# A change to a kernel

A Trainium2 kernel in raw Bass. Each change is traced through the code before it is run; then its result is given, and at the end why.

## The inputs

From the reference program:

~~~python
D_MODEL = 1024
BATCH = 1
SEQ = 256
DEPTH = 2
DEC_BATCH = 8
DEC_SEQ = 1
PAST_LEN = 256
PAGE_SIZE = 128
F32 = jnp.float32
EPS = 1e-6
POOL_WIDTH = D_MODEL // 4
POOL_GROUPS = 4
POOL_GROUP_WIDTH = POOL_WIDTH // POOL_GROUPS
POOL_WINDOWS = (2, 4, 8, 16)
POOL_PREV = max(POOL_WINDOWS) - 1
DIFF_HEADS = 4
DIFF_HEAD_DIM = D_MODEL // 16
DIFF_V_DIM = 2 * DIFF_HEAD_DIM
QK_WIDTH = DIFF_HEADS * 2 * DIFF_HEAD_DIM
ATTN_WIDTH = DIFF_HEADS * DIFF_V_DIM
Q_BLOCK = 128
SSM_WIDTH = D_MODEL // 4
SSM_GROUP_CH = 16
SSM_GROUPS = SSM_WIDTH // SSM_GROUP_CH
SSM_STATE = 64
DT_MIN = 0.001
DT_MAX = 0.1
IN_WIDTH = POOL_WIDTH + 2 * QK_WIDTH + ATTN_WIDTH + SSM_WIDTH
MIX_WIDTH = POOL_WIDTH + ATTN_WIDTH + SSM_WIDTH
NUM_BUCKETS = 32
MAX_EXACT = NUM_BUCKETS // 2
MAX_DISTANCE = 128
N_EXPERTS = 64
TOP_K = 8
N_EXPERT_GROUPS = 8
TOPK_GROUPS = 4
D_EXPERT = D_MODEL // 4
D_SHARED = D_EXPERT
ROUTED_SCALE = 2.5
kernel_name = 'hybrid_pool_diffattn_s5_moe_step'
~~~

The reference program's inputs, by name, type and shape:

~~~text
x_prompt: float32 [1, 256, 1024]
x_sample: float32 [8, 1, 1024]
cache_k: float32 [21, 2, 128, 4, 128]
cache_v: float32 [21, 2, 128, 4, 128]
state_pool: float32 [8, 2, 15, 256]
state_ssm_re: float32 [8, 2, 16, 64]
state_ssm_im: float32 [8, 2, 16, 64]
page_table: int32 [8, 2]
c_prompt: float32 [1, 1024]
c_sample: float32 [8, 1024]
rel_bias: float32 [32, 4]
w_ada: float32 [2, 1024, 6144]
b_ada: float32 [2, 6144]
norm1_g: float32 [2, 1024]
norm2_g: float32 [2, 1024]
final_g: float32 [1024]
w_in: float32 [2, 1024, 2048]
w_out: float32 [2, 1024, 1024]
pool_w: float32 [2, 4, 64, 64]
pool_scale: float32 [2, 256]
lam_q1: float32 [2, 64]
lam_k1: float32 [2, 64]
lam_q2: float32 [2, 64]
lam_k2: float32 [2, 64]
subln_g: float32 [2, 128]
ssm_a_re: float32 [2, 16, 64]
ssm_a_im: float32 [2, 16, 64]
ssm_log_dt: float32 [2, 16]
ssm_b_re: float32 [2, 16, 64, 16]
ssm_b_im: float32 [2, 16, 64, 16]
ssm_c_re: float32 [2, 16, 16, 64]
ssm_c_im: float32 [2, 16, 16, 64]
ssm_d: float32 [2, 256]
glu_w: float32 [2, 256, 256]
glu_b: float32 [2, 256]
router_w: float32 [2, 1024, 64]
router_bias: float32 [2, 64]
exp_w_gate: float32 [2, 64, 1024, 256]
exp_w_up: float32 [2, 64, 1024, 256]
exp_w_down: float32 [2, 64, 256, 1024]
shared_w_gate: float32 [2, 1024, 256]
shared_w_up: float32 [2, 1024, 256]
shared_w_down: float32 [2, 256, 1024]
~~~

## The kernel

This version passes the check below. Parts that the changes do not touch are left out, as marked.

~~~python
import math
import numpy as np
import concourse.bass as bass
# ... lines 4 to 10 stand in the diff
AX = mybir.AxisListType
P = 128
D = 1024
KD = D // P
DEPTH = 2
NP_ = 256
NS = 8
T = NP_ + NS
# ... lines 19 to 25 left out
PROJ = IN_W // P
SG, SN, SCH = 16, 64, 16
SC = SG * SN // P
PAST, PAGE = 256, 128
PAGES = PAST // PAGE
ROWS = NS * HEADS * 2
NE, TOPK, NG, TOPG = 64, 8, 8, 4
# ... lines 33 to 35 left out
SEG = 2048
ADA_SEGS, IN_SEGS, OUT_SEGS = 6 * D // 256, IN_W // 256, D // 256
WIDE_ADA, WIDE_IN = ADA_SEGS // 2, IN_SEGS // 2
WIDE_OUT = WIDE_ADA + WIDE_IN
WIDE_SHARED = WIDE_OUT + 1
WIDE_FILLS = WIDE_SHARED + 1
NARROW_SHARED = OUT_SEGS - 1
# ... lines 43 to 58 stand in the diff
TWO_PI_B = 2 * math.pi - 6.28125
R_BADA, R_N1, R_N2, R_PS, R_SD, R_GB, R_SUB, R_AR, R_AI = 0, 48, 56, 64, 66, 68, 70, 71, 79
# ... lines 61 to 65 left out
K_HALF = K_T + NP_
K_LOW = K_HALF + 2
# ... lines 68 to 73 left out
K_ONE = K_LAM + 2 * DEPTH
K_BEFORE = K_ONE + P
K_FIRST = K_BEFORE + P
# ... lines 77 to 83 stand in the diff
    t = np.arange(NP_)
    for half in range(4):
        rows = slice(64 * (half % 2), 64 * (half % 2) + 64)
        cols = slice(K_INV + NP_ * (half // 2), K_INV + NP_ * (half // 2) + NP_)
# ... lines 88 to 91 left out
    low = np.arange(NG)[None, :] < np.arange(NG)[:, None]
# ... lines 93 to 105 left out
        c[:, K_LAM + 2 * l + 1] = 1.0 - init
    c[:, K_ONE:K_ONE + P] = 1.0
# ... lines 108 to 119 stand in the diff
        self.sem, self.per_layer, self.first = sem, per_layer, first
    def by(self, layer, k):
        return layer * self.per_layer + self.first + k
    def parts(self):
# ... lines 124 to 126 left out
        self.eng, self.sem, self.made = eng, sem, 0
# ... lines 128 to 135 left out
def program(nc, a, out):
# ... lines 137 to 144 left out
    def placed(name, of, first, shape, dt):
        return nc.alloc_sbuf_tensor_at(name, shape, dt, offset=places[of] + 4 * first)
    def sem(name):
        return keep(nc.semaphore(name))
    def sig(name, per_layer):
        return Signal(sem(name), per_layer)
    cst = sb("cst", [P, K_END])
    xT = sb("xT", [P, KD, T])
    hT = sb("hT", [P, KD, T])
    projT = sb("projT", [P, PROJ, T])
    mixT = sb("mixT", [P, KD, T])
    wide = sb("wide", [P, 2, 2, SEG])
    narrow = sb("narrow", [P, 2, SEG])
    vbuf = sb("vbuf", [P, 4, PAGES, 512])
    kbuf = sb("kbuf", [P, 2, PAGES, 512])
    sinT = sb("sinT", [P, SC, NP_])
    cosT = sb("cosT", [P, SC, NP_])
    oT = sb("oT", [P, HEADS, T])
    rowsP = sb("rowsP", [P, 4, 512])
    biasT = sb("biasT", [P, HEADS, NP_])
    biasS = sb("biasS", [ROWS, PAST + 1])
    scratch = sb("scratch", [P, 4224])
# ... lines 167 to 174 left out
    bbT = sb("bbT", [P, 2, 2, P])
# ... lines 176 to 198 left out
    sm = sb("sm", [P, 64])
# ... lines 200 to 214 left out
    ps = keep(nc.psum_tensor("ps", [P, 8, 512], F32))
    skew = nc.dram_tensor("skew", (HEADS * P * BUCKET_COLS,), F32, kind="Internal").ap()
    hrows = nc.dram_tensor("hrows", (T, D), F32, kind="Internal").ap()
    yrows_k = nc.dram_tensor("yrows_k", (T * TOPK, D), F32, kind="Internal").ap()
# ... lines 219 to 221 left out
    half = cst[:, K_HALF:K_HALF + 2]
# ... lines 223 to 251 left out
    act_sh = scratch[:, 0:2 * T].rearrange("p (f t) -> p f t", f=2)
    scT = scratch[0:NE, 2 * T:3 * T]
    PICK = 3 * T
    pick_b = scratch[:, PICK:PICK + 3 * TOPK * BLOCKS].rearrange("p (t k b) -> p t k b", t=3, k=TOPK)
# ... lines 256 to 278 stand in the diff
    idx_w = placed("idx_w", "prodm", 0, [P, SPARE], U32)
    gk = placed("gk", "prodm", SPARE, [P, 3, TOPK], F32)
    gsel = placed("gsel", "qk", 0, [NS * TOPK, NS], F32)
    gflat = placed("gflat", "qk", NS, [NS * TOPK, 1], F32)
    shared_p = rowsP[:, :, :].rearrange("p a b -> p (a b)").rearrange("p (c t) -> p c t", c=KD)
    shared_s = i0t[:, 0]
    ysum = [placed("ysum0", "cosT", 0, [P, D], F32), placed("ysum1", "rowsP", D, [P, D], F32)]
# ... lines 286 to 293 stand in the diff
    spares = cflat[:, 384:448]
    spare_row = cflat[:, 448:512]
    o8, b8, p8 = (cflat[:, 512 + 24 * n:536 + 24 * n].rearrange("p (t k) -> p t k", t=3) for n in range(3))
    idx_f = cflat[:, 592:592 + BLOCKS]
    biased = cflat[:, 800:992].rearrange("p (t e) -> p t e", t=3)
    masked = cflat[:, 992:1184].rearrange("p (t e) -> p t e", t=3)
# ... lines 300 to 306 stand in the diff
    start_zeroed = sem("start_zeroed")
    start_copied_v = sem("start_copied_v")
# ... lines 309 to 312 left out
    wide_free, wide_loaded = sem("wide_free"), [sem("wide_loaded0"), sem("wide_loaded1")]
# ... lines 314 to 329 left out
    ada_late = sig("ada_late", WIDE_ADA - ADA_FIRST)
# ... lines 331 to 365 left out
    attn_mixed = sig("attn_mixed", 1)
# ... lines 367 to 375 left out
    st_ready, y_ready, ssm_mixed = sig("ssm_vector", 3).parts()
    st_turned, glu_made = sig("ssm_tensor", 2).parts()
    st_copied = sig("st_copied", 1)
    out_made = sig("out_made", KD)
# ... lines 380 to 386 left out
    table_made = sig("table_made", 3)
    rows_ready = sig("rows_ready", 1)
    spare_ready = sig("spare_ready", 1)
# ... lines 390 to 394 left out
    sh_made = sig("sh_made", 2)
    sh_silu = sig("sh_silu", 1)
    sh_act = sig("sh_act", 1)
    sh_down = sig("sh_down", KD)
    sh_copied = sig("sh_copied", KD)
# ... lines 400 to 420 stand in the diff
    gsel_ready = sig("gsel_ready", 1)
    moe_turned = sig("moe_turned", KD)
# ... lines 423 to 427 left out
    last = {k: sem("last_" + k) for k in ("turned", "copied")}
    vlink, alink, plink = sem("vector_link"), sem("scalar_link"), sem("pool_link")
    layer_stores = Signal(stores, 16 * N_STORE)
# ... lines 431 to 445 stand in the diff
    def narrow_at(layer, f):
        return narrow_loaded[f % 2], 16 * (layer * (NARROW_FILLS // 2) + f // 2 + 1)
    @block.sync
    def _(sp):
# ... lines 450 to 453 left out
        def load(sem_, dst, src):
            sp.dma_start(dst, src, allow_slow_non_contiguous=True).then_inc(sem_, 16)
        def load_parameters(layer):
            sp.wait_ge(start_zeroed, 1)
            sp.wait_ge(params_free, layer + 1)
            n0 = [0]
            def par(dst, src):
                n0[0] += 1
                load(params_loaded.sem, dst, src)
# ... lines 463 to 494 left out
        def wide_fill(layer, f):
# ... lines 496 to 502 left out
            sp.wait_ge(wide_free, layer * WIDE_FILLS + f + 1)
            for j in range(2):
                sp.dma_start(seg(wide[:, f % 2, j]), columns(w, s + j)).then_inc(wide_loaded[f % 2], 16)
# ... lines 506 to 513 left out
        sp.sem_inc(wide_free, 2)
        sp.sem_inc(narrow_free, 2)
        for layer in range(DEPTH):
# ... lines 517 to 521 left out
            sp.wait_ge(wide_free, layer * WIDE_FILLS + WIDE_OUT + 1)
# ... lines 523 to 525 left out
            for f in range(NARROW_SHARED):
                sp.wait_ge(narrow_free, layer * NARROW_FILLS + f + 1)
                sp.dma_start(seg(narrow[:, f % 2]), columns(wout, f + 1)).then_inc(narrow_loaded[f % 2], 16)
            sp.wait_ge(wide_free, layer * WIDE_FILLS + WIDE_SHARED + 1)
            for j, name in enumerate(("shared_w_gate", "shared_w_up")):
                sp.dma_start(seg(wide[:, 1, j]), a[name][layer].rearrange("(k p) n -> p k n", p=P)).then_inc(wide_loaded[1], 16)
# ... lines 532 to 571 stand in the diff
                for t in range(2):
                    sp.dma_start(ypart[t][g // 2][:, 2 * (g % 2):2 * (g % 2) + 2, :],
                                 ytok_k[P * t:P * t + P, 2 * g:2 * g + 2, :]).then_inc(y_loaded[g].sem, 16)
            sp.dma_start(ysam[:, :], yrows_k[TOPK * NP_:TOPK * T, :]).then_inc(ysam_loaded.sem, 16)
        yrows = projT[:, :, :].rearrange("p a b -> p (a b)")[:, 0:3 * D].rearrange("p (a b) -> p a b", a=3)
        for t in range(3):
            sp.wait_ge(last["copied"], 2 * t + 2)
            dst, n = (out["y_prompt"][0, P * t:P * t + P, :], P) if t < 2 else (out["y_sample"][:, 0, :], NS)
            sp.dma_start(dst, yrows[0:n, t, :]).then_inc(y_stored, 16)
        sp.wait_ge(y_stored, 48)
    @block.gpsimd
    def _(pool):
        gp = nc.gpsimd
        def load(sem_, dst, src):
            pool.dma_start(dst, src, allow_slow_non_contiguous=True).then_inc(sem_, 16)
        chain = Links(pool, plink)
# ... lines 588 to 610 left out
        for layer in range(DEPTH):
# ... lines 612 to 649 left out
            def store(dst, src):
                st[0] += 1
                pool.dma_start(dst, src, allow_slow_non_contiguous=True).then_inc(stores, 16)
# ... lines 653 to 681 left out
            for t in range(3):
                n = P if t < 2 else NS
                pool.wait_ge(htok_copied.sem, htok_copied.by(layer, 2 * t + 2))
# ... lines 685 to 696 stand in the diff
                                        bass.IndirectOffsetOnAxis(ap=idx_w[:, o:o + 1], axis=0),
# ... lines 698 to 714 stand in the diff
                if n == 9:
# ... lines 716 to 729 stand in the diff
    def _(pe):
        mm = nc.tensor.matmul
        def turn(dst, src, n):
            return nc.tensor.transpose(dst, src, ident[0:n, 0:n])
# ... lines 734 to 752 left out
        mm(ps[0:ROWS, 2, 0:PAST + 1], relbs[:, :, :, :].rearrange("p a b c -> p (a b c)"),
           cst[0:32, K_BKT:K_BKT + PAST + 1], start=True, stop=True).then_inc(start_ready, 1)
        def sum_squares(bank, done):
            for k in range(KD):
                ins = mm(ps[:, bank, 0:T], ones, hT[:, k, :], start=k == 0, stop=k == KD - 1)
            ins.then_inc(done, 1)
        pe.wait_ge(start_vector, 2)
        for layer in range(DEPTH):
            def W(s, k=1):
                pe.wait_ge(s.sem, s.by(layer, k))
# ... lines 763 to 937 left out
            for p in range(SC // 2):
# ... lines 939 to 950 left out
                for j in range(2):
                    c = 2 * p + j
                    cols = slice(32 * (c % 4), 32 * (c % 4) + 32)
                    for r in range(2):
                        ins = mm(ps[cols, 4 + c // 4, 0:T], cT[:, r, c // 4, cols], hs[:, r, j, :],
                                 start=r == 0, stop=r == 1, skip_group_check=True,
                                 tile_position=(0, 32 * (c % 4)))
# ... lines 958 to 1028 left out
            for f in range(4):
# ... lines 1030 to 1032 left out
                if f == 1:
                    ins.then_inc(sh_made.sem, 1)
            ins.then_inc(sh_made.sem, 1)
            W(chosen_ready)
            before = cst[:, K_BEFORE:K_BEFORE + P]
            for t in range(4):
                dst = ps[:, 6, NE * t:NE * t + NE]
# ... lines 1040 to 1048 left out
            for c in range(KD):
# ... lines 1050 to 1053 left out
                ins.then_inc(sh_down.sem, 1)
            for t in range(3):
                n = P if t < 2 else NS
                W(picks_ready, t + 1)
                for k in range(TOPK):
                    ins = mm(ps[:, 6, 256:256 + BLOCKS], pick_a[t % 2][0:n, k, :], pick_b[0:n, t, k, :],
                             start=t + k == 0, stop=(t, k) == (2, TOPK - 1), skip_group_check=True)
# ... lines 1061 to 1101 stand in the diff
                if n + 1 < NSTEP:
                    turn_x(n + 1)
# ... lines 1104 to 1119 left out
        pe.wait_ge(squares.sem, squares.by(DEPTH, 1))
        sum_squares(0, sumsq.sem)
        pe.wait_ge(h_ready.sem, h_ready.by(DEPTH, 2))
# ... lines 1123 to 1129 left out
    def _(se):
        act_ = nc.scalar.activation
        chain = Links(se, alink)
        se.wait_ge(start_loaded, 16 * 8)
        act_(xrows[0:NC, 3, :], xrows[0:NC, 3, :], ACT.Silu).then_inc(start_silu, 1)
        for h in range(HEADS):
            se.wait_ge(start_ready, KD + h + 1)
            act_(skews[:, h, 0:PAST + 1], ps[:, 4 + h, 0:PAST + 1], ACT.Copy).then_inc(start_copied_a, 1)
        se.wait_ge(skew_moved, 16)
        se.wait_ge(start_vector, 2)
        quarter = sm[:, 0:1]
        for layer in range(DEPTH):
            def W(s, k=1):
                se.wait_ge(s.sem, s.by(layer, k))
            def ada_copy(q, bank):
# ... lines 1145 to 1147 left out
                dst = (modrow if q < ADA_FIRST else modrow_late)[:, q % 2, :]
# ... lines 1149 to 1223 left out
            for n in range(2 * HEADS):
# ... lines 1225 to 1230 left out
                if n % 2 == 1:
                    ada_copy(ADA_FIRST + 2 + h, 5)
                    W(pv_made, h + 1)
                    act_(oT[:, h, 0:NP_], ps[:, 4, 0:NP_], ACT.Copy).then_inc(pv_copied.sem, 1)
# ... lines 1235 to 1237 left out
            act_(osq, oT[:, :, :], ACT.Square).then_inc(o_squared.sem, 1)
            W(o_var)
            act_(osd, osd, ACT.Sqrt).then_inc(o_sd.sem, 1)
            for c in range(2):
                W(pool_made, c + 1)
                act_(mixT[:, c, :], ps[:, 6 + c, 0:T], ACT.Copy, scale=pT[:, R_PS + c:R_PS + c + 1]).then_inc(pool_mixed.sem, 1)
# ... lines 1244 to 1248 left out
            act_(strow[:, 1, :], ps[:, 1, 0:P], ACT.Copy).then_inc(st_copied.sem, 1)
            W(o_normed)
            act_(mixT[:, 2:6, :], osd, ACT.Copy, scale=sm[:, 7:8]).then_inc(attn_mixed.sem, 1)
# ... lines 1252 to 1258 left out
            W(pool_prompt)
            act_(hT[:, :, :], xT[:, :, :], ACT.Square).then_inc(squares.sem, 1)
# ... lines 1261 to 1278 stand in the diff
                n = P if t < 2 else NS
                for g in range(2):
# ... lines 1281 to 1287 stand in the diff
            for c in range(KD):
                W(sh_down, c + 1)
# ... lines 1290 to 1309 stand in the diff
        act_(rstd[:, :], rstd[:, :], ACT.Sqrt).then_inc(sd_ready.sem, 1)
        yrows = projT[:, :, :].rearrange("p a b -> p (a b)")[:, 0:3 * D].rearrange("p (a b) -> p a b", a=3)
        for t in range(3):
            n = P if t < 2 else NS
            se.wait_ge(last["turned"], t + 1)
            for g in range(2):
                act_(yrows[0:n, t, 512 * g:512 * g + 512], ps[0:n, 1 + 2 * t + g, :], ACT.Copy).then_inc(last["copied"], 1)
    @block.vector
    def _(dve):
        v = nc.vector
        ts, tt, stt, cp = v.tensor_scalar, v.tensor_tensor, v.scalar_tensor_tensor, v.tensor_copy
        chain = Links(dve, vlink)
# ... lines 1322 to 1327 left out
        for k in range(KD):
            dve.wait_ge(start_ready, k + 1)
            cp(xT[:, k, :], ps[:, k % 4, 0:T]).then_inc(start_copied_v, 1)
# ... lines 1331 to 1342 left out
        def norm(wait_sum, bank, var_done, wait_sd, A, B, done):
            wait_sum()
            ts(rstd[:, :], ps[:, bank, 0:T], 1.0 / D, EPS, ALU.mult, ALU.add).then_inc(var_done, 1)
# ... lines 1346 to 1362 left out
        for layer in range(DEPTH):
            def W(s, k=1):
                dve.wait_ge(s.sem, s.by(layer, k))
# ... lines 1366 to 1469 left out
            for r in range(2):
                for h in range(2):
                    src = ps[:, 6, 256 * r:256 * r + 256].rearrange("p (t k h c) -> p t k h c", t=2, k=4, h=2)[:, :, :, h, :]
                    dst = cT[:, r].rearrange("p t (k h c) -> p t k h c", k=4, h=2)[:, :, :, h, :]
# ... lines 1474 to 1600 left out
            tt(osd, osd, oT[:, :, :], ALU.mult).then_inc(o_normed.sem, 1)
            W(ada_late, WIDE_ADA - ADA_FIRST)
            tt(modT[:, 16:48, :], modT[:, 16:48, :],
               pT[:, R_BADA + 16:R_BADA + 48].unsqueeze(2).to_broadcast([P, 32, NC]), ALU.add).then_inc(mod_ready.sem, 1)
# ... lines 1605 to 1612 left out
            tt(mixT[:, 6:8, :], zv, gv, ALU.mult).then_inc(ssm_mixed.sem, 1)
            for c in range(KD):
                W(out_made, c + 1)
                g = modT[:, 16 + c, :]
                tt(sm[:, 32 + 8 * (c % 2):40 + 8 * (c % 2)], ps[:, c % 4, NP_:T], g[:, 1:NC], ALU.mult)
                chain(stt(xT[:, c, 0:NP_], ps[:, c % 4, 0:NP_], g[:, 0:1], xT[:, c, 0:NP_], ALU.mult, ALU.add))
# ... lines 1619 to 1644 stand in the diff
            chain(cp(scr[0:NS, 2, :], ps[0:NS, 6, 2 * NE:3 * NE]))
            chain(tt(biased[:, :, :], scr[:, :, :], rbias[:, :].unsqueeze(1).to_broadcast([P, 3, NE]), ALU.add))
# ... lines 1647 to 1652 left out
            low = cst[:, K_LOW:K_LOW + NG * NG].rearrange("p (i j) -> p i j", i=NG)
# ... lines 1654 to 1681 left out
            W(sh_made, 2)
            tt(act_sh[:, :, :], act_sh[:, :, :], ps[:, 2:4, 0:T], ALU.mult).then_inc(sh_act.sem, 1)
# ... lines 1684 to 1730 stand in the diff
                    chain(ts(kept, order[:, :, :], 0.0, None, ALU.is_gt))
# ... lines 1732 to 1744 left out
                else:
# ... lines 1746 to 1753 stand in the diff
                if n == 0:
                    W(sh_copied, KD)
                    tt(xT[:, :, 0:NP_], xT[:, :, 0:NP_], shared_p, ALU.add).then_inc(sh_added.sem, 1)
                    chain(tt(shared_s, shared_s, modT[:, 40:48, 1:NC], ALU.mult))
# ... lines 1758 to 1765 stand in the diff
            for k in range(TOPK):
# ... lines 1767 to 1785 left out
        norm(lambda: dve.wait_ge(sumsq.sem, sumsq.by(DEPTH, 1)), 0, var_ready.sem,
             lambda: dve.wait_ge(sd_ready.sem, sd_ready.by(DEPTH, 1)), finalg, None, h_ready.sem)
# ... lines 1788 to 1802 left out
    arrays, ins = {}, {}
# ... lines 1804 to 1806 left out
        ins[name] = nc.dram_tensor(f"in_{name}", x.shape, mybir.dt.from_np(x.dtype), kind="ExternalInput").ap()
# ... lines 1808 to 1811 left out
~~~

## The check

Each version is built for the chip and then run in the instruction-level simulator with its race detector on. The run must end, and the outputs must be finite and agree with the reference within bounds. A version can fail by a data race, a semaphore race, a deadlock, NaN or inf, wrong values, a read of memory that it has not written, or a refusal by the build. The simulator fills memory that was never written with NaN and refuses most reads of bytes that still belong to an earlier tile.

## Change 1, to the kernel above

~~~diff
--- before.py
+++ after.py
@@ -4,7 +4,6 @@
 from concourse import mybir
 F32 = mybir.dt.float32
 I32 = mybir.dt.int32
-F32R = mybir.dt.float32r
 U32 = mybir.dt.uint32
 ACT = mybir.ActivationFunctionType
 ALU = mybir.AluOpType
@@ -43,16 +42,20 @@
 ADA_FIRST = 4
 NARROW_FILLS = NARROW_SHARED + 1
 assert WIDE_FILLS % 2 == 0 and NARROW_FILLS % 2 == 0
-SPARE = T * TOPK // (P + 1)
+B = 64
+SPARE = T * TOPK // (B + 1)
 BLOCKS = NE + SPARE
-STEPS = [b for e in range(NE) for b in ([e, NE + e // 4] if e % 4 == 3 else [e])]
-assert NE // 4 == SPARE and sorted(STEPS) == list(range(BLOCKS))
+STEPS = [b for e in range(NE) for b in ([e, NE + e // 2] if e % 2 == 1 else [e])]
+assert NE // 2 == SPARE and sorted(STEPS) == list(range(BLOCKS))
 NSTEP = len(STEPS)
-MAIN_RAW = [[n for n in range(r, NSTEP, 3) if STEPS[n] < NE] for r in range(3)]
-MAIN_DOWN = [[n for n in range(r, NSTEP, 2) if STEPS[n] < NE] for r in range(2)]
+NRAW, NDOWN, NX, NY = 5, 4, 4, 4
+STEP_OF_RAW = [max(range(r, NSTEP, NRAW)) for r in range(NRAW)]
+assert STEP_OF_RAW[2] < STEP_OF_RAW[4] < NSTEP - 1
+MAIN_RAW = [[n for n in range(r, NSTEP, NRAW) if STEPS[n] < NE] for r in range(NRAW)]
+MAIN_DOWN = [[n for n in range(r, NSTEP, NDOWN) if STEPS[n] < NE] for r in range(NDOWN)]
 TOP = 16384
 PAD = 4096
-assert BLOCKS * P < TOP and T * TOPK < PAD
+assert BLOCKS * B < TOP and T * TOPK < PAD
 NEG = -1e30
 ROUND = 12582912.0
 TWO_PI_A = 6.28125
@@ -77,7 +80,8 @@
 K_SPARE = K_FIRST + NE
 K_DST = K_SPARE + NE
 K_ROW = K_DST + 3 * TOPK
-K_END = K_ROW + DEPTH
+K_Y = K_ROW + DEPTH
+K_END = K_Y + 1
 def shape_constants():
     c = np.zeros((P, K_END), np.float32)
     c[:, K_ID:K_ID + P] = np.eye(P)
@@ -108,12 +112,13 @@
     i = np.arange(P)
     c[:, K_BEFORE:K_BEFORE + P] = i[:, None] < i[None, :]
     e = np.arange(NE)
-    c[:, K_FIRST:K_FIRST + NE] = TOP - P * e
-    c[:, K_SPARE:K_SPARE + NE] = P * (NE - 1 - e)
+    c[:, K_FIRST:K_FIRST + NE] = TOP - B * e
+    c[:, K_SPARE:K_SPARE + NE] = B * (NE - 1 - e)
     token = P * np.arange(3)[None, :, None] + i[:, None, None]
     c[:, K_DST:K_DST + 3 * TOPK] = (TOPK * token + np.arange(TOPK) - PAD).reshape(P, -1)
     for l in range(DEPTH):
         c[:, K_ROW + l] = P * NE * l + i
+    c[:, K_Y] = 2 * PAD + i // 64
     return c
 class Signal:
     def __init__(self, sem, per_layer, first=0):
@@ -256,23 +261,20 @@
     ROW = PICK + 3 * TOPK * BLOCKS
     pick_a = [scratch[:, ROW:ROW + TOPK * P].rearrange("p (k r) -> p k r", k=TOPK),
               oT[:, :, :].rearrange("p a b -> p (a b)")[:, 0:TOPK * P].rearrange("p (k r) -> p k r", k=TOPK)]
-    KEEP = ROW + TOPK * P
-    order = scratch[:, KEEP:KEEP + 3 * NE].rearrange("p (t e) -> p t e", t=3)
-    spare_upto = scratch[:, KEEP + 3 * NE:KEEP + 4 * NE]
+    order = placed("order", "bbT", 0, [P, 3, NE], F32)
+    spare_upto = placed("spare_upto", "bbT", 3 * NE, [P, NE], F32)[:, :]
+    spare_e = placed("spare_e", "bbT", 4 * NE, [P, SPARE], F32)[:, :]
     kept = scratch[:, ROW + TOPK * NE:ROW + TOPK * NE + 3 * NE].rearrange("p (t e) -> p t e", t=3)
     gate_of = scratch[:, ROW:ROW + TOPK * NE].rearrange("p (k e) -> p k e", k=TOPK)
-    spare_is = scratch[:, ROW:ROW + SPARE * NE].rearrange("p (o e) -> p o e", o=SPARE)
-    silu = scratch[:, PICK:PICK + 512].rearrange("p (n f) -> p n f", n=2)
-    act = scratch[:, PICK + 512:PICK + 1024].rearrange("p (n f) -> p n f", n=2)
-    actT = scratch[:, PICK + 1024:PICK + 1536].rearrange("p (n j r) -> p n j r", n=2, j=2)
-    raw_at = [("wide", 0), ("projT", 0), ("wide", 2 * SEG)]
+    spare_is = scratch[:, PICK:PICK + SPARE * NE].rearrange("p (o e) -> p o e", o=SPARE)
+    silu, act, actT = (scratch[:, PICK + 256 * n:PICK + 256 * n + 256].rearrange("p (n f) -> p n f", n=2) for n in range(3))
+    raw_at = [("vbuf", 0), ("kbuf", 0), ("wide", 0), ("projT", 0), ("wide", 2 * SEG)]
     raw = [placed(f"raw{n}", of, first, [P, 2, SEG], F32) for n, (of, first) in enumerate(raw_at)]
-    r_low = [placed(f"r_low{n}", of, first, [P, 2, SEG], F32R) for n, (of, first) in enumerate(raw_at)]
-    r_high = [placed(f"r_high{n}", of, 0, [P, 2, SEG], F32R) for n, of in enumerate(("vbuf", "kbuf"))]
-    xg = [placed(f"xg{n}", "cosT", D * n, [P, D], F32) for n in range(2)]
-    r_xhi = [placed(f"r_xhi{n}", "mixT", D * n, [P, KD, P], F32R) for n in range(2)]
-    r_xlo = [placed(f"r_xlo{n}", "hT", D * n, [P, KD, P], F32R) for n in range(2)]
-    ytok = [placed(f"ytok{n}", "rowsP", D * n, [P, D], F32) for n in range(2)]
+    down_at = [("narrow", 0), ("mixT", 0), ("narrow", SEG), ("hT", 0)]
+    dn = [placed(f"dn{n}", of, first, [P, 2, D], F32) for n, (of, first) in enumerate(down_at)]
+    xg = [placed(f"xg{n}", "cosT", 512 * n, [P, 512], F32) for n in range(NX)]
+    xTs = [placed(f"xTs{n}", "oT", 512 * n, [P, 4, P], F32) for n in range(2)]
+    ytok = [placed(f"ytok{n}", "rowsP", 512 * n, [P, 512], F32) for n in range(NY)]
     htok = placed("htok", "projT", 0, [P, 3, D], F32)
     idx_x = placed("idx_x", "decS", 0, [P, BLOCKS], U32)
     idx_y = placed("idx_y", "stS", 0, [P, BLOCKS], U32)
@@ -286,8 +288,6 @@
     ysam = placed("ysam", "rowsP", 0, [NS * TOPK, D], F32)
     ypart = [[placed("ypart00", "vbuf", 0, [P, 4, D], F32), placed("ypart01", "kbuf", 0, [P, 4, D], F32)],
              [placed("ypart10", "projT", 0, [P, 4, D], F32), placed("ypart11", "narrow", 0, [P, 4, D], F32)]]
-    def plain(t):
-        return t.bitcast(F32)
     cflat = cosT[:, :, :].rearrange("p a b -> p (a b)")
     chosen = cflat[:, 0:192].rearrange("p (t e) -> p t e", t=3)
     beyond = cflat[:, 192:384].rearrange("p (t e) -> p t e", t=3)
@@ -300,7 +300,6 @@
     pairs = cflat[:, 1184:1376].rearrange("p (t g e) -> p t g e", t=3, g=NG)
     pairs2 = cflat[:, 1376:1568].rearrange("p (t g e) -> p t g e", t=3, g=NG)
     g8 = cflat[:, 1568:1760].rearrange("p (t g e) -> p t g e", t=3, g=NG)
-    spare_e = sm[:, 48:48 + SPARE]
     start_loaded = sem("start_loaded")
     pages_loaded = sem("pages_loaded")
     start_ready = sem("start_ready")
@@ -400,21 +399,20 @@
     sh_added = sig("sh_added", 1)
     out_first_used = sig("out_first_used", 1)
     out_last_used = sig("out_last_used", 1)
-    raw_loaded = [sig(f"raw_loaded{r}", 32 * len(MAIN_RAW[r])) for r in range(3)]
-    down_loaded = [sig(f"down_loaded{r}", 16 * len(MAIN_DOWN[r])) for r in range(2)]
+    raw_loaded = [sig(f"raw_loaded{r}", 32 * len(MAIN_RAW[r])) for r in range(NRAW)]
+    down_loaded = [sig(f"down_loaded{r}", 16 * len(MAIN_DOWN[r])) for r in range(NDOWN)]
     spare_raw, spare_down = sig("spare_raw", 32 * SPARE), sig("spare_down", 16 * SPARE)
-    x_gathered = [sig(f"x_gathered{r}", 16 * NSTEP // 2) for r in range(2)]
-    y_scattered = [sig(f"y_scattered{r}", 16 * NSTEP // 2) for r in range(2)]
-    w_high, w_low = sig("w_high", 2 * NSTEP), sig("w_low", 2 * NSTEP)
+    x_gathered = [sig(f"x_gathered{r}", 16 * NSTEP // NX) for r in range(NX)]
+    y_scattered = [sig(f"y_scattered{r}", 16 * NSTEP // NY) for r in range(NY)]
     x_turned = sig("x_turned", NSTEP)
-    x_high, x_low = sig("x_high", NSTEP), sig("x_low", NSTEP)
+    x_copied = sig("x_copied", NSTEP)
     gu_made = sig("gu_made", NSTEP)
     silu_ready = sig("silu_ready", NSTEP)
     act_ready = sig("act_ready", NSTEP)
     act_turned = sig("act_turned", NSTEP)
     actT_ready = sig("actT_ready", NSTEP)
     down_made = sig("down_made", NSTEP)
-    y_copied_a, y_copied_v = sig("y_copied_a", NSTEP), sig("y_copied_v", NSTEP)
+    y_copied = sig("y_copied", NSTEP)
     y_loaded = [sig(f"y_loaded{g}", 32) for g in range(4)]
     ysam_loaded = sig("ysam_loaded", 16)
     y_summed = sig("y_summed", 2)
@@ -431,15 +429,15 @@
     def raw_at_step(layer, n):
         if STEPS[n] >= NE:
             return spare_raw.sem, spare_raw.by(layer, 32 * (STEPS[n] - NE + 1))
-        return raw_loaded[n % 3].sem, raw_loaded[n % 3].by(layer, 32 * (MAIN_RAW[n % 3].index(n) + 1))
+        return raw_loaded[n % NRAW].sem, raw_loaded[n % NRAW].by(layer, 32 * (MAIN_RAW[n % NRAW].index(n) + 1))
     def down_at_step(layer, n):
         if STEPS[n] >= NE:
             return spare_down.sem, spare_down.by(layer, 16 * (STEPS[n] - NE + 1))
-        return down_loaded[n % 2].sem, down_loaded[n % 2].by(layer, 16 * (MAIN_DOWN[n % 2].index(n) + 1))
+        return down_loaded[n % NDOWN].sem, down_loaded[n % NDOWN].by(layer, 16 * (MAIN_DOWN[n % NDOWN].index(n) + 1))
     def gathered_at(layer, n):
-        return x_gathered[n % 2].sem, x_gathered[n % 2].by(layer, 16 * (n // 2 + 1))
+        return x_gathered[n % NX].sem, x_gathered[n % NX].by(layer, 16 * (n // NX + 1))
     def scattered_at(layer, n):
-        return y_scattered[n % 2].sem, y_scattered[n % 2].by(layer, 16 * (n // 2 + 1))
+        return y_scattered[n % NY].sem, y_scattered[n % NY].by(layer, 16 * (n // NY + 1))
     block = keep(nc.Block())
     def wide_at(layer, f):
         return wide_loaded[f % 2], 32 * (layer * (WIDE_FILLS // 2) + f // 2 + 1)
@@ -532,40 +530,49 @@
             def gate_up(n):
                 b = STEPS[n]
                 if n == 0:
+                    sp.wait_ge(attn_mixed.sem, attn_mixed.by(layer, 1))
+                elif n == 1:
+                    sp.wait_ge(ada_late.sem, ada_late.by(layer, WIDE_ADA - ADA_FIRST))
+                    sp.wait_ge(ssm_mixed.sem, ssm_mixed.by(layer, 1))
+                elif n == 2:
                     sp.wait_ge(out_first_used.sem, out_first_used.by(layer, 1))
-                elif n == 1:
+                elif n == 3:
                     sp.wait_ge(hrows_stored.sem, hrows_stored.by(layer, 48))
-                elif n == 2:
+                elif n == 4:
                     sp.wait_ge(sh_made.sem, sh_made.by(layer, 2))
                 else:
-                    sp.wait_ge(gu_made.sem, gu_made.by(layer, n - 2))
+                    sp.wait_ge(gu_made.sem, gu_made.by(layer, n - NRAW + 1))
                 for j, name in enumerate(("exp_w_gate", "exp_w_up")):
-                    sp.dma_start(raw[n % 3][:, j], a[name][layer, b].rearrange("(p k) n -> p (k n)", p=P))\
-                        .then_inc(raw_loaded[n % 3].sem, 16)
+                    sp.dma_start(raw[n % NRAW][:, j], a[name][layer, b].rearrange("(p k) n -> p (k n)", p=P))\
+                        .then_inc(raw_loaded[n % NRAW].sem, 16)
             def down(n):
                 b = STEPS[n]
                 if n == 0:
                     sp.wait_ge(out_last_used.sem, out_last_used.by(layer, 1))
                 elif n == 1:
+                    sp.wait_ge(out_made.sem, out_made.by(layer, KD))
+                elif n == 2:
                     sp.wait_ge(sh_down.sem, sh_down.by(layer, KD))
+                elif n == 3:
+                    sp.wait_ge(sh_made.sem, sh_made.by(layer, 2))
                 else:
-                    sp.wait_ge(down_made.sem, down_made.by(layer, n - 1))
-                sp.dma_start(narrow[:, n % 2], a["exp_w_down"][layer, b].rearrange("(p j) n -> p (j n)", p=P))\
-                    .then_inc(down_loaded[n % 2].sem, 16)
+                    sp.wait_ge(down_made.sem, down_made.by(layer, n - NDOWN + 1))
+                sp.dma_start(dn[n % NDOWN][:, :, :].rearrange("p j n -> p (j n)"),
+                             a["exp_w_down"][layer, b].rearrange("(p j) n -> p (j n)", p=P))\
+                    .then_inc(down_loaded[n % NDOWN].sem, 16)
             for n in range(NSTEP + 2):
                 if n < NSTEP and STEPS[n] < NE:
                     gate_up(n)
-                if n == 0:
+                if n == 1:
                     sp.wait_ge(narrow_free, layer * NARROW_FILLS + NARROW_SHARED + 1)
                     sp.dma_start(narrow[:, 1].rearrange("p (k n) -> p k n", k=2),
                                  a["shared_w_down"][layer].rearrange("(k p) n -> p k n", p=P)).then_inc(narrow_loaded[1], 16)
-                    down(0)
-                elif n >= 3 and STEPS[n - 2] < NE:
+                if n >= 2 and STEPS[n - 2] < NE:
                     down(n - 2)
             if layer + 1 < DEPTH:
                 for f in range(2):
                     wide_fill(layer + 1, f)
-            for r in range(2):
+            for r in range(NY):
                 sp.wait_ge(y_scattered[r].sem, y_scattered[r].by(layer + 1, 0))
             ytok_k = yrows_k.rearrange("(t k) n -> t k n", k=TOPK)
             for g in range(4):
@@ -685,12 +692,15 @@
                 load(hrows_stored.sem, hrows[P * t:P * t + n, :], htok[0:n, t, :])
             def gather(n):
                 b = STEPS[n]
-                pool.indirect_dma_start(xg[n % 2][:, :], None, hrows, bass.IndirectOffsetOnAxis(ap=idx_x[:, b:b + 1], axis=0),
-                                        bounds_check=T - 1, oob_is_err=False).then_inc(x_gathered[n % 2].sem, 16)
+                pool.indirect_dma_start(xg[n % NX][:, :], None, hrows.rearrange("t (h d) -> (t h) d", h=2),
+                                        bass.IndirectOffsetOnAxis(ap=idx_x[:, b:b + 1], axis=0),
+                                        bounds_check=2 * T - 1, oob_is_err=False).then_inc(x_gathered[n % NX].sem, 16)
             def scatter(n):
                 b = STEPS[n]
-                pool.indirect_dma_start(yrows_k, bass.IndirectOffsetOnAxis(ap=idx_y[:, b:b + 1], axis=0), ytok[n % 2][:, :], None,
-                                        bounds_check=T * TOPK - 1, oob_is_err=False).then_inc(y_scattered[n % 2].sem, 16)
+                pool.wait_ge(y_copied.sem, y_copied.by(layer, n + 1))
+                pool.indirect_dma_start(yrows_k.rearrange("t (h d) -> (t h) d", h=2),
+                                        bass.IndirectOffsetOnAxis(ap=idx_y[:, b:b + 1], axis=0), ytok[n % NY][:, :], None,
+                                        bounds_check=2 * T * TOPK - 1, oob_is_err=False).then_inc(y_scattered[n % NY].sem, 16)
             def spare_weights(name, dst, o, done):
                 v = "l e (p k) n -> (l e p) (k n)"
                 pool.indirect_dma_start(dst, None, a[name].rearrange(v, p=P),
@@ -698,17 +708,25 @@
                                         bounds_check=P * NE * (layer + 1) - 1, oob_is_err=False).then_inc(done, 16)
             pool.wait_ge(rows_ready.sem, rows_ready.by(layer, 1))
             pool.wait_ge(hrows_stored.sem, hrows_stored.by(layer, 48))
-            gather(0)
-            gather(1)
+            for n in range(NX):
+                gather(n)
             pool.wait_ge(spare_ready.sem, spare_ready.by(layer, 1))
             for n in range(NSTEP):
-                if n + 2 < NSTEP:
+                if n + NX < NSTEP:
                     pool.wait_ge(x_turned.sem, x_turned.by(layer, n + 1))
-                    gather(n + 2)
-                if n + 3 < NSTEP and STEPS[n + 3] >= NE:
+                    gather(n + NX)
+                m = n + NRAW
+                if n == 0:
+                    assert STEPS[2] >= NE
+                    pool.wait_ge(out_first_used.sem, out_first_used.by(layer, 1))
+                    for j, name in enumerate(("exp_w_gate", "exp_w_up")):
+                        spare_weights(name, raw[2][:, j], STEPS[2] - NE, spare_raw.sem)
+                    pool.wait_ge(sh_down.sem, sh_down.by(layer, KD))
+                    spare_weights("exp_w_down", dn[2][:, :, :].rearrange("p j n -> p (j n)"), STEPS[2] - NE, spare_down.sem)
+                if m < NSTEP and STEPS[m] >= NE:
                     pool.wait_ge(gu_made.sem, gu_made.by(layer, n + 1))
                     for j, name in enumerate(("exp_w_gate", "exp_w_up")):
-                        spare_weights(name, raw[(n + 3) % 3][:, j], STEPS[n + 3] - NE, spare_raw.sem)
+                        spare_weights(name, raw[m % NRAW][:, j], STEPS[m] - NE, spare_raw.sem)
                 if n == 8:
                     pool.wait_ge(gk_ready.sem, gk_ready.by(layer, 1))
                     load(sgate_moved.sem, sgate, gk[0:NS, 2, :])
@@ -716,14 +734,10 @@
                     pool.wait_ge(sgate_moved.sem, sgate_moved.by(layer, 16))
                     load(sgate_moved.sem, gflat[:, :], sgate.rearrange("b (k one) -> (b k) one", one=1))
                 if n >= 1:
-                    pool.wait_ge(y_copied_a.sem, y_copied_a.by(layer, n))
-                    pool.wait_ge(y_copied_v.sem, y_copied_v.by(layer, n))
                     scatter(n - 1)
-                if n + 1 < NSTEP and STEPS[n + 1] >= NE:
-                    pool.wait_ge(down_made.sem, down_made.by(layer, n))
-                    spare_weights("exp_w_down", narrow[:, (n + 1) % 2], STEPS[n + 1] - NE, spare_down.sem)
-            pool.wait_ge(y_copied_a.sem, y_copied_a.by(layer, NSTEP))
-            pool.wait_ge(y_copied_v.sem, y_copied_v.by(layer, NSTEP))
+                m = n - 1 + NDOWN
+                if n >= 1 and m < NSTEP and STEPS[m] >= NE:
+                    spare_weights("exp_w_down", dn[m % NDOWN][:, :, :].rearrange("p j n -> p (j n)"), STEPS[m] - NE, spare_down.sem)
             scatter(NSTEP - 1)
         pool.wait_ge(stores, DEPTH * layer_stores.per_layer)
     @block.tensor
@@ -1061,41 +1075,38 @@
                 ins.then_inc(table_made.sem, 1)
             def turn_x(n):
                 pe.wait_ge(*gathered_at(layer, n))
-                for k in range(KD):
-                    ins = turn(ps[:, k // 4, P * (k % 4):P * (k % 4) + P], xg[n % 2][:, P * k:P * k + P], P)
-                    if (n, k) == (NSTEP - 1, 0):
-                        ins.then_inc(wide_free, 2)
+                if n >= 2:
+                    W(x_copied, n - 1)
+                for k in range(4):
+                    ins = turn(ps[:, n % 2, P * k:P * k + P], xg[n % NX][:, P * k:P * k + P], P)
+                    if (n, k) in ((STEP_OF_RAW[2] + 1, 0), (STEP_OF_RAW[4] + 1, 0)):
+                        ins.then_inc(wide_free, 1)
                 ins.then_inc(x_turned.sem, 1)
             def gate_up(n):
-                W(x_high, n + 1)
-                W(x_low, n + 1)
-                W(w_low, 2 * n + 2)
-                high, low = (t[:, :, :].rearrange("p j (k n) -> p k j n", k=KD) for t in (r_high[n % 2], r_low[n % 3]))
-                xh, xl = r_xhi[n % 2], r_xlo[n % 2]
-                dst = ps[:, 2 + n % 2, :]
+                W(x_copied, n + 1)
+                pe.wait_ge(*raw_at_step(layer, n))
+                w = raw[n % NRAW][:, :, :].rearrange("p j (k q s) -> p k s j q", k=KD, s=2)
                 for k in range(KD):
-                    mm(dst, xh[:, k, :], high[:, k], start=k == 0, stop=False)
-                    mm(dst, xh[:, k, :], low[:, k], start=False, stop=False)
-                    ins = mm(dst, xl[:, k, :], high[:, k], start=False, stop=k == KD - 1)
+                    for h in range(2):
+                        ins = mm(ps[64 * h:64 * h + 64, 2 + n % 2, 0:256], xTs[n % 2][:, k % 4, 64 * (k // 4):64 * (k // 4) + 64],
+                                 w[:, k, h], start=k == 0, stop=k == KD - 1, skip_group_check=True, tile_position=(0, 64 * h))
                 ins.then_inc(gu_made.sem, 1)
             def down(n):
                 W(actT_ready, n + 1)
                 pe.wait_ge(*down_at_step(layer, n))
-                if n >= 1:
-                    W(y_copied_a, n)
-                    W(y_copied_v, n)
-                elif n == 0:
+                if n >= 2:
+                    W(y_copied, n - 1)
+                else:
                     W(sh_copied, KD)
-                w = narrow[:, n % 2].rearrange("p (j n) -> p j n", j=2)
-                for h in range(2):
-                    for j in range(2):
-                        ins = mm(ps[:, 5 + h, :], actT[:, n % 2, j, :], w[:, j, 512 * h:512 * h + 512], start=j == 0, stop=j == 1)
+                for j in range(2):
+                    for h in range(2):
+                        ins = mm(ps[64 * h:64 * h + 64, 5 + n % 2, :], actT[:, n % 2, 64 * j:64 * j + 64],
+                                 dn[n % NDOWN][:, j, 512 * h:512 * h + 512], start=j == 0, stop=j == 1,
+                                 skip_group_check=True, tile_position=(0, 64 * h))
                 ins.then_inc(down_made.sem, 1)
             def turn_act(n):
                 W(act_ready, n + 1)
-                for j in range(2):
-                    ins = turn(ps[:, 4, P * j:P * j + P], act[:, n % 2, P * j:P * j + P], P)
-                ins.then_inc(act_turned.sem, 1)
+                turn(ps[:, 4, 0:P], act[:, n % 2, :], P).then_inc(act_turned.sem, 1)
             turn_x(0)
             for n in range(NSTEP):
                 gate_up(n)
@@ -1261,18 +1272,13 @@
             W(ssm_mixed)
             W(var_ready, 2)
             act_(rstd[:, :], rstd[:, :], ACT.Sqrt).then_inc(sd_ready.sem, 1)
-            def high_weights(n):
-                se.wait_ge(*raw_at_step(layer, n))
-                for j in range(2):
-                    act_(r_high[n % 2][:, j], raw[n % 3][:, j], ACT.Copy).then_inc(w_high.sem, 1)
-            def high_x(n):
+            def copy_x(n):
                 W(x_turned, n + 1)
-                act_(r_xhi[n % 2][:, :, :], ps[:, 0:2, :].rearrange("p b (k r) -> p (b k) r", k=4), ACT.Copy).then_inc(x_high.sem, 1)
-            def copy_y(n):
-                W(down_made, n + 1)
-                if n >= 2:
-                    se.wait_ge(*scattered_at(layer, n - 2))
-                act_(ytok[n % 2][:, 0:512], ps[:, 5, :], ACT.Copy).then_inc(y_copied_a.sem, 1)
+                if n == 0:
+                    W(table_made, 3)
+                elif n >= 2:
+                    W(gu_made, n - 1)
+                act_(xTs[n % 2][:, :, :].rearrange("p k r -> p (k r)"), ps[:, n % 2, :], ACT.Copy).then_inc(x_copied.sem, 1)
             W(logits)
             act_(scT, ps[0:NE, 5, 0:T], ACT.Sigmoid).then_inc(scores_sig.sem, 1)
             for t in range(3):
@@ -1281,7 +1287,6 @@
                     W(htok_made, 2 * t + g + 1)
                     act_(htok[0:n, t, :].rearrange("p (k q) -> p q k", k=KD)[:, 64 * g:64 * g + 64, :],
                          ps[0:n, (4, 7)[g], :].rearrange("p (q k) -> p q k", k=KD), ACT.Copy).then_inc(htok_copied.sem, 1)
-            high_weights(0)
             W(sh_made, 1)
             act_(act_sh[:, :, :], ps[:, 0:2, 0:T], ACT.Silu).then_inc(sh_silu.sem, 1)
             se.wait_ge(cache_stored, layer + 2)
@@ -1290,20 +1295,13 @@
                 bank = (4, 5, 7)[c % 3]
                 act_(shared_p[:, c, :], ps[:, bank, 0:NP_], ACT.Copy, scale=modT[:, 40 + c, 0:1])
                 act_(shared_s[:, c, :], ps[:, bank, NP_:T], ACT.Copy).then_inc(sh_copied.sem, 1)
-            high_weights(1)
-            high_x(0)
+            copy_x(0)
+            W(spare_ready)
             for n in range(NSTEP):
+                if n + 1 < NSTEP:
+                    copy_x(n + 1)
                 W(gu_made, n + 1)
-                act_(silu[:, n % 2, :], ps[:, 2 + n % 2, 0:256], ACT.Silu).then_inc(silu_ready.sem, 1)
-                if n + 1 < NSTEP:
-                    high_x(n + 1)
-                if n == 1:
-                    W(sh_added)
-                if n >= 1:
-                    copy_y(n - 1)
-                if n + 2 < NSTEP:
-                    high_weights(n + 2)
-            copy_y(NSTEP - 1)
+                act_(silu[:, n % 2, :], ps[:, 2 + n % 2, 0:128], ACT.Silu).then_inc(silu_ready.sem, 1)
         se.wait_ge(x_ready.sem, DEPTH + 1)
         act_(hT[:, :, :], xT[:, :, :], ACT.Square).then_inc(squares.sem, 1)
         se.wait_ge(var_ready.sem, var_ready.by(DEPTH, 1))
@@ -1619,26 +1617,17 @@
                 tt(xT[:, c, NP_:T], xT[:, c, NP_:T], sm[:, 32 + 8 * (c % 2):40 + 8 * (c % 2)], ALU.add).then_inc(out_added.sem, 1)
             W(out_added, KD)
             norm(lambda: W(sumsq, 2), 4, var_ready.sem, lambda: W(sd_ready, 2), scA[:, 1], modT[:, 24:32, :], h_ready.sem)
-            def low_weights(n, parts=range(2)):
-                for j in parts:
-                    W(w_high, 2 * n + j + 1)
-                    tt(r_low[n % 3][:, j], raw[n % 3][:, j], plain(r_high[n % 2][:, j]), ALU.subtract).then_inc(w_low.sem, 1)
-            def low_x(n):
-                W(x_high, n + 1)
-                tt(r_xlo[n % 2][:, :, :], ps[:, 0:2, :].rearrange("p b (k r) -> p (b k) r", k=4), plain(r_xhi[n % 2][:, :, :]),
-                   ALU.subtract).then_inc(x_low.sem, 1)
             def activate(n):
                 W(silu_ready, n + 1)
-                tt(act[:, n % 2, :].rearrange("p (j q) -> p q j", j=2), silu[:, n % 2, :].rearrange("p (q j) -> p q j", j=2),
-                   ps[:, 2 + n % 2, 256:512].rearrange("p (q j) -> p q j", j=2), ALU.mult).then_inc(act_ready.sem, 1)
+                tt(act[:, n % 2, :], silu[:, n % 2, :], ps[:, 2 + n % 2, 128:256], ALU.mult).then_inc(act_ready.sem, 1)
             def copy_y(n):
                 W(down_made, n + 1)
-                if n >= 2:
-                    dve.wait_ge(*scattered_at(layer, n - 2))
-                cp(ytok[n % 2][:, 512:1024], ps[:, 6, :]).then_inc(y_copied_v.sem, 1)
+                if n >= NY:
+                    dve.wait_ge(*scattered_at(layer, n - NY))
+                cp(ytok[n % NY][:, :], ps[:, 5 + n % 2, :]).then_inc(y_copied.sem, 1)
             def copy_actT(n):
                 W(act_turned, n + 1)
-                cp(actT[:, n % 2], ps[:, 4, 0:256].rearrange("p (j r) -> p j r", j=2)).then_inc(actT_ready.sem, 1)
+                cp(actT[:, n % 2, :], ps[:, 4, 0:P]).then_inc(actT_ready.sem, 1)
             W(scores_turned)
             v.memset(chosen[:, 2, :], 0.0)
             cp(scr[:, 0:2, :], ps[:, 6, 0:2 * NE].rearrange("p (t e) -> p t e", t=2))
@@ -1684,47 +1673,47 @@
             W(places_made)
             counts = ps[:, 6, 3 * NE:4 * NE]
             place = ps[:, 6, 0:3 * NE].rearrange("p (t e) -> p t e", t=3)
-            chain(ts(spares, counts, float(P + 1), None, ALU.is_ge))
-            chain(stt(spares, counts, float(2 * P + 1), spares, ALU.is_ge, ALU.add))
+            chain(ts(spares, counts, float(B + 1), None, ALU.is_ge))
+            for j in range(2, -(-T // B)):
+                chain(stt(spares, counts, float(j * B + 1), spares, ALU.is_ge, ALU.add))
             chain(v.tensor_tensor_scan(spare_upto, ones[:, 0:NE], spares, 0.0, ALU.mult, ALU.add))
             chain(tt(spares, spare_upto, spares, ALU.subtract))
-            chain(stt(spare_row, spares, float(P), cst[:, K_SPARE:K_SPARE + NE], ALU.mult, ALU.add))
+            chain(stt(spare_row, spares, float(B), cst[:, K_SPARE:K_SPARE + NE], ALU.mult, ALU.add))
             tt(order[:, :, :], cst[:, K_FIRST:K_FIRST + NE].unsqueeze(1).to_broadcast([P, 3, NE]), place, ALU.subtract)
-            chain(stt(beyond[:, :, :], place, float(P), spare_row.unsqueeze(1).to_broadcast([P, 3, NE]), ALU.is_ge, ALU.mult))
+            chain(stt(beyond[:, :, :], place, float(B), spare_row.unsqueeze(1).to_broadcast([P, 3, NE]), ALU.is_ge, ALU.mult))
             chain(tt(order[:, :, :], order[:, :, :], beyond[:, :, :], ALU.subtract))
             chain(tt(order[:, :, :], order[:, :, :], chosen[:, :, :], ALU.mult))
             for t in range(3):
                 ins = v.max(t8[:, t, :], order[:, t, :])
             chain(ins)
             chain(ts(o8, t8[:, :, :], -1.0, float(TOP), ALU.mult, ALU.add))
-            chain(ts(b8, o8, 1.0 / P, -63.5 / P, ALU.mult, ALU.add))
+            chain(ts(b8, o8, 1.0 / B, -(B - 1) / (2 * B), ALU.mult, ALU.add))
             chain(ts(b8, b8, ROUND, ROUND, ALU.add, ALU.subtract))
-            chain(stt(p8, b8, -float(P), o8, ALU.mult, ALU.add))
+            chain(stt(p8, b8, -float(B), o8, ALU.mult, ALU.add))
             iota = cst[:, K_T:K_T + P]
             dst8 = cst[:, K_DST:K_DST + 3 * TOPK].rearrange("p (t k) -> p t k", t=3)
             for t in range(3):
                 n = P if t < 2 else NS
                 if t == 2:
                     W(table_made, 1)
-                tt(pick_a[t % 2][0:n], iota[0:n].unsqueeze(1).to_broadcast([n, TOPK, P]),
-                   p8[0:n, t, :].unsqueeze(2).to_broadcast([n, TOPK, P]), ALU.is_equal)
+                for h in range(2):
+                    tt(pick_a[t % 2][0:n, :, B * h:B * h + B], iota[0:n, 0:B].unsqueeze(1).to_broadcast([n, TOPK, B]),
+                       p8[0:n, t, :].unsqueeze(2).to_broadcast([n, TOPK, B]), ALU.is_equal)
                 chain(tt(pick_b[0:n, t], iota[0:n, 0:BLOCKS].unsqueeze(1).to_broadcast([n, TOPK, BLOCKS]),
                          b8[0:n, t, :].unsqueeze(2).to_broadcast([n, TOPK, BLOCKS]), ALU.is_equal))
                 tt(pick_b[0:n, t], pick_b[0:n, t], dst8[0:n, t, :].unsqueeze(2).to_broadcast([n, TOPK, BLOCKS]), ALU.mult)\
                     .then_inc(picks_ready.sem, 1)
-            low_weights(0)
             W(table_made, 3)
             table = ps[:, 6, 256:256 + BLOCKS]
             chain(ts(idx_f, table, 1.0 / TOPK, PAD / TOPK - 0.4375, ALU.mult, ALU.add))
-            ts(idx_y[:, :], table, float(PAD), None, ALU.add)
-            ts(idx_x[:, :], idx_f, ROUND, ROUND, ALU.add, ALU.subtract).then_inc(rows_ready.sem, 1)
+            ts(idx_y[:, :], table, 2.0, cst[:, K_Y:K_Y + 1], ALU.mult, ALU.add)
+            chain(ts(idx_f, idx_f, ROUND, ROUND, ALU.add, ALU.subtract))
+            ts(idx_x[:, :], idx_f, 2.0, half[:, 1:2], ALU.mult, ALU.add).then_inc(rows_ready.sem, 1)
             chain(tt(spare_is, spare_upto.unsqueeze(1).to_broadcast([P, SPARE, NE]),
                      iota[:, 0:SPARE].unsqueeze(2).to_broadcast([P, SPARE, NE]), ALU.is_le))
             chain(v.tensor_reduce(spare_e, spare_is, AX.X, ALU.add))
             ts(idx_w[:, :], spare_e, float(P), cst[:, K_ROW + layer:K_ROW + layer + 1], ALU.mult, ALU.add)\
                 .then_inc(spare_ready.sem, 1)
-            low_weights(1)
-            low_x(0)
             links = [None, None]
             def gates(t):
                 if t == 0:
@@ -1746,8 +1735,6 @@
                     chain(ins)
             for n in range(NSTEP):
                 activate(n)
-                if n + 1 < NSTEP:
-                    low_x(n + 1)
                 if n >= 1:
                     copy_y(n - 1)
                 copy_actT(n)
@@ -1758,8 +1745,6 @@
                     tt(xT[:, :, NP_:T], xT[:, :, NP_:T], shared_s, ALU.add)
                 if 1 <= n <= 3:
                     gates(n - 1)
-                if n + 2 < NSTEP:
-                    low_weights(n + 2)
             copy_y(NSTEP - 1)
             W(sgate_moved, 32)
             ts(gsel[:, :], cst[0:NS * TOPK, K_AB:K_AB + NS], gflat[:, :], None, ALU.mult).then_inc(gsel_ready.sem, 1)
~~~

### Trace

1. The hunks in order.
   - Header: `F32R` is dropped. `B = 64`, so `SPARE` = 2112 // 65 = 32, `BLOCKS` = 96, `NSTEP` = 96. `STEPS` has one spare block in three. The rings become `NRAW` 5, `NDOWN` 4, `NX` 4, `NY` 4.
   - Constants: `K_FIRST` and `K_SPARE` are in units of B. `K_Y` is new.
   - Buffers: `order`, `spare_upto`, `spare_e` go into bbT. `spare_is`, `silu`, `act`, `actT` sit at PICK. raw uses vbuf, kbuf, wide, projT, wide. dn uses narrow, mixT, narrow, hT. xg is in cosT, xTs in oT, ytok in rowsP.
   - Semaphores: per-slot lists are resized. `spare_raw` and `spare_down` stay single, with more counts. The split copies become `x_copied` and `y_copied`.
   - SP: new first-use waits and ring distances.
   - Pool: half-row gathers and scatters, and spare weights issued further ahead.
   - PE: banks 0/1 for x, 2/3 for gate/up, 4 for act, 5/6 for down, with column tiles of 64.
   - ACT: `copy_x`, silu. DVE: counting by 64, index tables, `copy_y`.

2. Build-time asserts. `STEPS` = 0, 1, 64, 2, 3, 65, and so on, so step n is spare when n % 3 == 2. `STEP_OF_RAW` = [95, 91, 92, 93, 94], and 92 < 94 < 95 holds. `STEPS[2]` = 64 ≥ NE holds. 96 divides by 4 for the gather and scatter totals.

3. Spaces. ROW = 792 + 3·8·96 = 3096. pick_a ends at 4120, within 4224. spare_is ends at 792 + 2048 = 2840. bbT holds 512 words and 288 are used. xg fills cosT's 2048 exactly. dn in mixT or hT needs 2048 of 2112. The sizes of decS, stS and prodm, which carry the wider index tiles, are left out.

4. Is 32 spares enough? An expert with s spares has at least 64s + 1 tokens. 33 spares would need more than 2112 picks, so 32 suffices. `range(2, 5)` tests 129, 193 and 257, so a count of 264 gives 4 spares and five blocks. The arithmetic covers it.

5. Do positions land in the right block? For place ≥ 64, o = place + 64(63 + spares before), so place 64 goes to block 64 + spares before. Rounding uses o/64 − 63/128, so offset 63 gives +0.492 and stays in its block. For the rows, `idx_y` = 2·table + 8192 + h. An occupied place gives 2(8·token + k) + h. An empty one gives at least 8192, above 4223, and is dropped. `idx_x` doubles the token and adds `half[:, 1:2]`, whose filling is left out. An empty place gives at least 1024, above 527.

6. Layouts. htok places feature 8q + k at 128k + q, so the first 512 columns hold k = 0..3. xTs slice `k % 4, 64 * (k // 4)` is then chunk k for 64 tokens. The weight view takes column 2q + h, output partitions 64h.. hold that half, and `actT` columns 64j carry rows 2q + j. That matches `(p j) n -> p (j n)`. Output partitions 0 and 64 agree with tile positions (0, 0) and (0, 64). Their `start` flags clear different quadrants, which the Trainium skill's PSUM page makes independent.

7. Can PSUM or xTs be overwritten in use? `turn_x(2)` waits x_copied 1, which is copy_x(0), before bank 0. `copy_x(2)` waits gu_made 1 before xTs[0]. down(2) waits y_copied 1 before bank 5. down(1) takes bank 6 after actT_ready 2, and DVE makes that after reading the table. At the end, turn_x(95) waits x_copied 94, which is copy_x(93). These lines order each reuse.

8. Do the rings stall? Gathers 0..3 precede the loop, and gather 4 waits for spare_ready and x_turned 1. Pool at n = 0 waits gu_made 1, which needs only slot 0's raw data and x. Pool at n = 1 waits y_copied 1, which needs steps 0 and 1, both loaded by SP. copy_x(n + 1) before silu(n) needs only gate_up(n − 1). No cycle shows in the printed lines. PE's loop tail is left out.

9. Can `wide` be refilled early? `wide_free` rises at turn_x(93) and turn_x(95), which follow gate_up(92) and gate_up(94) on PE. Matmuls complete in program order there, so both halves are finished.

10. The spare weights. Does one semaphore still serve? The wait for step n is `spare_raw.by(layer, 32 * (STEPS[n] - NE + 1))`: step 2 needs 32, step 5 needs 64. In layer 0, Pool's n = 0 trip issues two DMAs for step 2 into raw[2], each adding 16. It next waits for sh_down and issues dn[2]. Then m = 5 is spare, so it waits `gu_made.by(layer, 1)` and issues two DMAs for step 5 into raw[0], on the same `spare_raw.sem`.

11. Does anything make step 2's pair finish before step 5's pair starts? gu_made 1 marks gate_up(0), which reads raw[0] loaded by SP. It says nothing of raw[2]. Pool never waits on `spare_raw`, and the first consumer is gate_up(2). Four DMAs totalling 64 can therefore be in flight while PE waits for 32. The Trainium skill's DMA page says that each of the 16 engines adds its own +1 and that two DMAs in flight sharing one semaphore can pass a wait before the first has landed. A shared queue orders issue, not completion, across engines.

12. Is it a startup accident? Middle trip: at n = 45, m = 50 is spare and issued after gu_made 46, while spare step 47 may still be loading for gate_up(47). Last: step 95 is issued after gate_up(90), before gate_up(92) has waited. Before the change, spares were five steps apart and issued three ahead, so the previous one was always consumed first. Spacing is now three with a lookahead of five.

13. `spare_down`: at n = 2 step 5 goes into dn[1] after scatter(1)'s wait y_copied 2, which needs down(1) only. down(2), the consumer of the first spare load, waits 16 and may still be pending. The same overlap holds at every spare. The per-slot lists `raw_loaded`, `down_loaded` and `x_gathered` avoid this: each new issue there follows the consumption of that slot's previous load.

14. Weighing. Arithmetic, layouts, PSUM reuse and ring waits hold. The shared spare semaphores let increments of a later load satisfy an earlier wait, from step 2 of layer 0 on. A race detector that follows semaphore contributors should report that wait first, ahead of any stale weight read it permits. The forecast is a semaphore race on `spare_raw`. The remaining doubt is whether the simulator treats the Pool queue as completing in order, and the unseen tile sizes.

Verdict before the run: it fails with a semaphore race (chance of passing: 17 in 100).

### Result

The version failed with a semaphore race.

~~~text
SemaphoreRace: PE (I-4760) waits for semaphore $215 spare_raw >= 32, which can be met by Pool (I-1376) (incremented it to 16), Pool (I-1379) (incremented it to 32) and also by Pool (I-1387) (incremented it to 48), Pool (I-1390) (incremented it to 64): on hardware the wait may pass after either.
~~~

## Trying a fix

Steps 10 to 12 found it: PE (I-4760) waits for `spare_raw` >= 32, while Pool's step 5 pair (I-1387, I-1390, to 48 and 64) follows step 2's pair (I-1376, I-1379) unordered. Step 13 finds the same in `spare_down`. A repair can order each issue behind the previous load's full count; Pool can wait for that itself.

~~~diff
--- before.py
+++ after.py
@@ -726,4 +726,5 @@
                 if m < NSTEP and STEPS[m] >= NE:
                     pool.wait_ge(gu_made.sem, gu_made.by(layer, n + 1))
+                    pool.wait_ge(spare_raw.sem, spare_raw.by(layer, 32 * (STEPS[m] - NE)))
                     for j, name in enumerate(("exp_w_gate", "exp_w_up")):
                         spare_weights(name, raw[m % NRAW][:, j], STEPS[m] - NE, spare_raw.sem)
@@ -738,4 +739,5 @@
                 m = n - 1 + NDOWN
                 if n >= 1 and m < NSTEP and STEPS[m] >= NE:
+                    pool.wait_ge(spare_down.sem, spare_down.by(layer, 16 * (STEPS[m] - NE)))
                     spare_weights("exp_w_down", dn[m % NDOWN][:, :, :].rearrange("p j n -> p (j n)"), STEPS[m] - NE, spare_down.sem)
             scatter(NSTEP - 1)
~~~

Before step 5's pair Pool now waits for 32, so increments to 48 and 64 come after those PE counts; `spare_down` likewise waits for 16. Later spares follow the same arithmetic. Each new wait needs only DMAs that Pool has already issued, so it closes no cycle, and it takes no semaphore or space. The ring distances stay. What remains is a second fault behind the first, such as an ordering in left-out lines around bbT, vbuf or kbuf. Chance of passing: 80 in 100.

The patched version passed the check.

The run confirms the two added waits as a cure for this check; the patched version was not run on a chip. Each lets Pool issue a spare load only once the previous one's full count has arrived. The price is overlap: successive spare loads on one semaphore are no longer in flight together, and Pool's later gathers and scatters queue behind the wait. Two alternating semaphores each for `spare_raw` and `spare_down` would be another remedy. The `spare_down` wait was not tested alone.

## Why change 1 failed

The deciding rule comes from the message and from the DMA page of the Trainium skill: a DMA posts its increments engine by engine, and one queue does not order completions. PE could read `raw[2]` before its weights land, so a chip would be harmed too. The old kernel also had one semaphore, but its spares were five steps apart and issued three ahead for gate/up and one ahead for down, so each was consumed before the next was issued.

The trace in hindsight. Steps 10 and 11 decided it, by following Pool to four loads before PE's wait. Step 12's spacing of three against a lookahead of five holds at n = 45 and n = 90. One clause of step 8 is false: `copy_x(n + 1)` does not need only gate_up(n − 1). It also waits `x_turned` n + 2, and PE issues turn_x(n + 1) after gate_up(n). Gate_up(n) does not wait for silu(n), so no stall follows. One clause of step 13 is false too: y_copied 2 does not need down(1) only. DVE runs `copy_y(1)` after `activate(2)`, so it also needs gate_up(2). Down(2) is still pending then, since DVE makes actT_ready 3 only after `copy_y(1)`, and the overlap on `spare_down` stands.

The doubt in step 14 about Pool-queue order is settled: the checker does not take completions as ordered. The patched version clears the other doubt, the unseen tile sizes, for this check.

Step 13's second fault, `spare_down`, is not in the message; the patched version removes it by a wait of the same kind. Steps 3, 5 and 8 rested partly on left-out lines: tile sizes, the contents of `half`, and PE's loop tail.

To carry over. When a change deepens a ring or spaces its special loads more closely, compare spacing with lookahead for every semaphore those loads share. The DMAs of the next load on a semaphore must be issued only after the consumer's wait for the previous load has passed, or be ordered after that load's full count, for instance by the issuer's own wait for it; DMAs that one wait covers together, such as a gate/up pair, may share it.
